# A change to a kernel

A Trainium2 kernel in Tile. Each change is traced through the code before it is run; then its result is given, and at the end why.

## The inputs

From the reference program:

~~~python
D_MODEL = 1024
BATCH = 1
SEQ = 256
DEPTH = 1
D_MIX = D_MODEL
HG_HEADS = 4
HG_DK = 128
HG_DV = 128
HG_WIDTH = HG_HEADS * HG_DV
HG_CHUNK = 64
SA_HEADS = 4
SA_HEAD_DIM = 64
SA_WIDTH = SA_HEADS * SA_HEAD_DIM
IDX_HEADS = 8
IDX_DIM = 32
IDX_TOPK_MAX = 256
IDX_TOPK_DIV = 4
Q_BLOCK = 128
CV_WIDTH = D_MIX - HG_WIDTH - SA_WIDTH
CV_WIDTH_FILTER = 31
D_FF = 4 * D_MODEL
N_MOD = 6
EPS = 1e-6
NEG_BIG = -1e30
TINY = 1e-30
IN_SIZES = (
    HG_HEADS * HG_DK,
    HG_HEADS * HG_DK,
    HG_WIDTH,
    HG_WIDTH,
    SA_WIDTH,
    SA_WIDTH,
    SA_WIDTH,
    IDX_HEADS * IDX_DIM,
    IDX_DIM,
    IDX_HEADS,
    2 * CV_WIDTH,
)
D_IN = sum(IN_SIZES)
DEPTH_2 = 2
CHUNK = 64
P_DIM = 256
MLA_HEADS = 8
MLA_NOPE = 64
MLA_ROPE = 32
MLA_V = 64
Q_LORA = 256
KV_LORA = 256
ROPE_BASE = 10000.0
SB_HEADS = 8
SB_DIM = 64
FOX_HEADS = 16
FOX_DIM = 64
D_FF_2 = ((-(-8 * D_MODEL // 3)) + 255) // 256 * 256
DEEPNORM_ALPHA = (2.0 * DEPTH_2) ** 0.25
N_EVEN = (DEPTH_2 + 1) // 2
def setup_inputs(seed=0):
    out = dict(first_inputs(seed))
    for name, value in second_inputs(seed + 1).items():
        if name != "x":
            out[name + "_2"] = value
    return out
def setup_inputs(seed=0):
    import zlib
    import numpy as np
    out = dict(_drawn_inputs(seed))
    spreads = {}
    factors = {'norm_mix_w': 5.028,
     'norm_mlp_w': 2.863,
     'hg_onorm_w': 8.0,
     'cv_b': 8.0,
     'cv_ln_w': 8.0,
     'cv_ln_b': 25.983,
     'a_q_norm_2': 8.0,
     'a_kv_norm_2': 8.0,
     'ple_b_gate_2': 8.0}
    for name, (base, spread) in spreads.items():
        noise = np.random.default_rng([zlib.crc32(name.encode()), seed]).standard_normal(out[name].shape)
        drawn = base * np.exp(spread * noise) if base else spread * noise
        out[name] = __import__('jax').numpy.asarray(drawn.astype(out[name].dtype))
    for name, factor in factors.items():
        out[name] = (out[name] * factor).astype(out[name].dtype)
    return out
~~~

## The kernel

This version passes the check below. Parts that the changes do not touch are left out, as marked.

~~~python
import math
from contextlib import ExitStack, contextmanager, nullcontext
from itertools import zip_longest
import numpy as np
import concourse.bass as bass
import concourse.tile as tile
from concourse import mybir
from concourse.masks import make_identity
F32 = mybir.dt.float32
F32R = mybir.dt.float32r
U8 = mybir.dt.uint8
AF = mybir.ActivationFunctionType
ALU = mybir.AluOpType
AX = mybir.AxisListType
PSUM = bass.MemoryType.PSUM
P = 128
T = 256
D = 1024
KT = 8
NEG = -1e30
TINY = 1e-30
ALPHA = 4.0 ** 0.25
N_MASK = 7
# ... lines 24 to 36 left out
class Net:
    def __init__(self, ctx, tc, a, out):
        self.ctx, self.tc, self.nc, self.a, self.out = ctx, tc, tc.nc, a, out
        self.const = ctx.enter_context(tc.tile_pool(name="const", bufs=1))
        self.wp = ctx.enter_context(tc.tile_pool(name="wp", bufs=1))
        self.xp = ctx.enter_context(tc.tile_pool(name="xp", bufs=1))
        self.sm = ctx.enter_context(tc.tile_pool(name="sm", bufs=4))
# ... lines 44 to 49 left out
        self.sides, self.active = [], []
        self.ends, self.extra_until, self.turn = {}, 0, 0
    def nm(self, s):
        self.uid += 1
        return f"{s}_{self.uid}"
    def ps(self, ring="ps"):
        ring = self.rings.get(ring, ring)
        return self.pp.tile([P, 512], F32, tag=ring, name=self.nm(ring), bufs=self.ring_bufs)
    def psum(self, bufs, rings={}):
        self.rings = rings
        return self.tc.tile_pool(name=self.nm("psum"), bufs=bufs, space=PSUM, reuse_waits="tile")
    def side_ps(self):
        return self.ps(self.side_ring)
    def small(self, shape, tag, bufs=4, dt=F32):
        return self.sm.tile(shape, dt, tag=tag, name=self.nm(tag), bufs=bufs)
    SPLITS, RAWS, PARTS, RAWS0, EXTRA = 5, 7, 7, 8, 3
    def mat(self, name, lead):
        m = self.a[name][lead]
        return m[0] if len(m.shape) == 3 else m
    def piece(self, name, lead, r0, r1, c0, c1, split=True):
        self.plan.append((name, lead, r0, r1, c0, c1, split))
    def _load(self, i):
        name, lead, r0, r1, c0, c1, _ = self.plan[i]
        nk, n = (r1 - r0) // P, c1 - c0
        if i < self.start_pieces and name == "ada_w":
            r = self.phase.tile([P, 1024], F32, tag="raw0", name=self.nm("raw0"), bufs=self.RAWS0)[:, :nk * n]
        else:
            r = self.wp.tile([P, 1024], F32, tag="raw", name=self.nm("raw"), bufs=self.RAWS)[:, :nk * n]
        self.nc.sync.dma_start(out=r.rearrange("p (k c) -> p k c", k=nk),
                               in_=self.mat(name, lead)[r0:r1, c0:c1].rearrange("(k p) c -> p k c", p=P))
        self.raws[i] = r
    def _split(self, i):
# ... lines 82 to 93 left out
        pool, sfx, bufs = self.wp, "", self.PARTS
# ... lines 95 to 98 left out
        hi = pool.tile([P, 1024], F32R, tag="whi" + sfx, name=self.nm("whi"), bufs=bufs)[:, :nk * n]
        lo = pool.tile([P, 1024], F32R, tag="wlo" + sfx, name=self.nm("wlo"), bufs=bufs)[:, :nk * n]
        self.split(hi, lo, r)
        self.ready[i] = cols(hi), cols(lo)
    def weight(self, *key):
        i = self.used
        assert self.plan[i][:6] == key, (self.plan[i], key)
        self.used += 1
        self.prefetch(i + 1 + self.ahead)
        return self.ready.pop(i)
    def prefetch(self, n):
        while True:
            if self.splitted < min(self.loaded, n):
                self._split(self.splitted)
                self.splitted += 1
            elif self.loaded < min(len(self.plan), max(self.splitted + self.RAWS, min(self.splitted + self.RAWS + self.RAWS0, self.start_pieces))):
                self._load(self.loaded)
                self.loaded += 1
            else:
                break
    def up_keys(self, name, lead, c0, n=256):
        if n <= P:
            return [(name, lead, 0, D, c0, c0 + n)]
        return [(name, lead, r, r + 512, c0, c0 + n) for r in (0, 512)]
    def down_keys(self, name, lead, r0, n=256, c=D):
        return [(name, lead, r, r + P, 0, c) for r in range(r0, r0 + n, P)]
    def plan_all(self, keys, split=True):
        for k in keys:
            self.piece(*k, split)
    def fetch(self, keys):
        parts = [self.weight(*k) for k in keys]
        return sum((p[0] for p in parts), []), sum((p[1] for p in parts), [])
    def up_w(self, *a, **k):
        return self.fetch(self.up_keys(*a, **k))
    def down_w(self, *a, **k):
        return self.fetch(self.down_keys(*a, **k))
    def split(self, hi, lo, src):
        self.last_hi = self.nc.scalar.copy(hi, src).ins
        self.nc.vector.tensor_tensor(lo, src, hi.bitcast(F32), op=ALU.subtract)
    @staticmethod
    def blocks(x, ks=range(KT)):
        return [x[0][:, k, :] for k in ks], [x[1][:, k, :] for k in ks]
    def ws(self, out, w, cols, x):
        wh, wl = w
        xh, xl = x
        mm = self.nc.tensor.matmul
        n = len(wh)
        for k in range(n):
            mm(out, wh[k][:, cols], xh[k], start=k == 0, stop=False)
            mm(out, wh[k][:, cols], xl[k], start=False, stop=False)
        for k in range(n):
            mm(out, wl[k][:, cols], xh[k], start=False, stop=k == n - 1)
    def as_(self, outs, x, ti, w, colss, st=True, sp=True):
        wh, wl = w
        xh, xl = x
        t = self.tsl(ti)
        mm = self.nc.tensor.matmul
# ... lines 156 to 163 left out
        return last.ins
    def rstd(self, out, var, eps, scale=1.0):
        nc = self.nc
        t = self.small([P, 1], "rs_t")
        nc.vector.tensor_scalar(t, var, scale, eps, op0=ALU.mult, op1=ALU.add)
        return nc.gpsimd.tensor_tensor(out, t, self.half, op=ALU.pow).ins
    def transpose_half(self, src, h, ring):
        p = self.ps(ring)
        for j in range(4):
            k = 4 * h + j
            self.nc.tensor.transpose(p[:, j * P:(j + 1) * P], src[:, k * P:(k + 1) * P], self.ident)
        return p.rearrange("p (k t) -> p k t", k=4)
    def tsl(self, ti):
        return slice(ti * P, (ti + 1) * P)
    def new_x(self):
        xh = self.xp.tile([P, KT, T], F32R, tag="xh", name=self.nm("xh"), bufs=2)
        xl = self.xp.tile([P, KT, T], F32R, tag="xl", name=self.nm("xl"), bufs=2)
        return xh, xl
    def square_sum(self, y):
        ss = self.small([P, 1], "n_ss")
        junk = self.big("xn", [P, D], bufs=2)
        self.nc.scalar.activation(out=junk, in_=y, func=AF.Square, accum_out=ss)
        return ss
    HALVES = (slice(0, 512), slice(512, D))
    def to_feature(self, src, ti, x, h, ring="ac"):
        ts, ks = self.tsl(ti), slice(4 * h, 4 * h + 4)
        p = self.transpose_half(src, h, ring)
        self.split(x[0][:, ks, ts], x[1][:, ks, ts], p)
# ... lines 192 to 244 left out
    def final_norm_tile(self, ti, x, g):
        rs = self.gated_residual(ti, 1)
        y = self.xtok[ti]
        for h in range(2):
            s = self.HALVES[h]
            self.nc.vector.scalar_tensor_tensor(y[:, s], y[:, s], rs, g[:, s], op0=ALU.mult, op1=ALU.mult)
            self.to_feature(y, ti, x, h)
    def load_vectors(self):
        nc, a = self.nc, self.a
        c = self.const
        self.ident = c.tile([P, P], F32, name="ident")
        make_identity(nc, self.ident)
        self.half = c.tile([P, 1], F32, name="half")
        nc.vector.memset(self.half, -0.5)
        self.ones = c.tile([P, P], F32, name="ones")
        nc.vector.memset(self.ones, 1.0)
        self.eps6 = c.tile([P, 1], F32, name="eps6")
        nc.vector.memset(self.eps6, 1e-6)
        self.sel = c.tile([P, P], F32, name="sel")
# ... lines 264 to 272 left out
    def group(self, items, name, queue):
        nc = self.nc
        rows = self.phase.tile([P, P], F32, tag="vrows", name=self.nm("vrows"), bufs=2)
# ... lines 276 to 283 left out
        def finish():
            p = self.ps()
            last = nc.tensor.transpose(p[:, :r], rows[:r, :], self.ident[:r, :r])
            t = self.const.tile([P, r], F32, name=name)
            nc.vector.tensor_copy(t, p[:, :r])
            for key, n in items:
                self.v[key] = t[:, pos[key]:pos[key] + n]
            return last.ins
        return finish
    def more_vectors(self):
# ... lines 294 to 296 left out
        cw = self.phase.tile([P, 256], F32, name="cvrows")
# ... lines 298 to 301 left out
        self.rope = c.tile([P, 2, 2, 16], F32, name="rope")
        nc.gpsimd.dma_start(out=self.rope.rearrange("p a b c -> p (a b c)"), in_=a["rope"])
        m32 = self.phase.tile([P, N_MASK * 64], mybir.dt.int32, name="m32")
        nc.gpsimd.dma_start(out=m32, in_=a["masks"])
        self.bf = c.tile([16, 1], F32, name="bf")
# ... lines 307 to 315 left out
        w4 = self.phase.tile([P, 64, 1], F32, name="cvw4")
        nc.vector.tensor_copy(w4.rearrange("p a b -> p (a b)"), p[:, :64])
        eye = self.phase.tile([P, 1, 32], F32, name="eye")
# ... lines 319 to 321 left out
        self.cvs = self.xp.tile([P, 64, 32], F32, tag="rows", name="cvs", bufs=1)
        nc.gpsimd.tensor_tensor(self.cvs, eye.to_broadcast([P, 64, 32]), w4.to_broadcast([P, 64, 32]), op=ALU.mult)
        self.mask = c.tile([P, N_MASK, 64], U8, name="masks")
        with self.tc.issue_after(self.last_f):
            nc.vector.tensor_copy(self.mask.rearrange("p a b -> p (a b)"), m32)
        self.mlamask = c.tile([P, 3 * P], F32, name="mlamask")
        nc.gpsimd.memset(self.mlamask, 0.0)
        self.carry = c.tile([P, 3 * P], F32, name="carry")
        nc.gpsimd.memset(self.carry, 1.0)
        for ti in range(2):
# ... lines 332 to 337 left out
        self.rep = c.tile([32, P], F32, name="rep")
# ... lines 339 to 342 left out
    def advance(self, n=1):
        for _ in range(n):
            while len(self.active) < self.depth and self.sides:
                self.active.append(self.sides.pop(0))
            if not self.active:
                return
            g = self.active.pop(0)
            try:
                next(g)
                self.active.append(g)
            except StopIteration:
                pass
    @staticmethod
    def together(*gens):
        for _ in zip_longest(*gens):
            pass
    def drain(self, left=0):
        while len(self.active) + len(self.sides) > left:
            self.advance()
            if not left:
                self.prefetch(min(self.splitted + 1, self.used + self.PARTS))
    def weave(self, main, steps, depth=2):
        self.depth = depth
        for _ in main:
            self.advance(steps)
    def up_units(self, w, x, p):
        for i in range(2):
            self.ws(p[:, i, :], w, slice(i * P, (i + 1) * P), x)
            if i == 0:
                yield
    def tok_units(self, w, x, p, n=256):
        for ti in range(2):
            self.as_([p[:, ti, :]], x, ti, w, [slice(0, n)])
            if ti == 0:
                yield
    def bank(self, n=256, ring="ps"):
        return self.ps(ring)[:, :2 * n].rearrange("p (c t) -> p c t", c=2)
    def big(self, tag, shape, dt=F32, bufs=1):
        return self.phase.tile(shape, dt, tag=tag, name=self.nm(tag), bufs=bufs)
    def ada(self):
        nc, c = self.nc, self.const
        cs = self.small([P, 8], "cs", bufs=1)
        nc.scalar.activation(out=cs, in_=self.v["c"], func=AF.Sigmoid)
        ca = self.small([P, 8], "ca", bufs=1)
        nc.vector.tensor_mul(ca, cs, self.v["c"])
        self.cb = c.tile([P, 8, 32], F32, name="cb")
        nc.vector.tensor_copy(self.cb, ca.unsqueeze(2).to_broadcast([P, 8, 32]))
        self.modc = c.tile([P, 4, 8], F32, name="modc")
    def plan_ada(self, m, q):
        self.plan_all(self.up_keys("ada_w", 0, m * D + q * 256), False)
# ... lines 393 to 415 left out
    def gate_bias(self, m):
        self.nc.scalar.dma_start(out=self.grow[:, m // 3, :],
                                 in_=self.a["ada_b"][0][m * D:(m + 1) * D].partition_broadcast(P))
    def load_tokens(self):
        self.xtok = []
        for ti in range(2):
            t = self.xp.tile([P, D], F32, tag="xtok", name=self.nm("xtok"), bufs=2)
            self.nc.scalar.dma_start(out=t, in_=self.a["x"][0][self.tsl(ti), :])
            self.xtok.append(t)
    def first_norm(self):
        nc = self.nc
        self.xt1 = self.big("xt", [P, KT, T])
        for ti in range(2):
            y = self.xtok[ti]
            rs = self.small([P, 1], "n_rs")
            self.norm_pow = self.rstd(rs, self.square_sum(y), 1e-6, 1.0 / D)
            xn = self.big("xn", [P, D], bufs=2)
            nc.vector.tensor_scalar(xn, y, rs, None, op0=ALU.mult)
            for h in range(2):
                nc.scalar.copy(self.xt1[:, 4 * h:4 * h + 4, self.tsl(ti)], self.transpose_half(xn, h, "ac"))
    def modulate(self, x, q):
        nc = self.nc
        xh, xl = x
        for k in (2 * q, 2 * q + 1):
            f = self.big("xf", [P, T], bufs=3)
            self.last_f = nc.vector.tensor_scalar(f, self.xt1[:, k, :], self.modc[:, 1, k:k + 1],
                                                  self.modc[:, 0, k:k + 1], op0=ALU.mult, op1=ALU.add).ins
            self.split(xh[:, k, :], xl[:, k, :], f)
    WARM = 12
    FIRST = [(2816, 296), (512, 512), (0, 512)]
    def plan_start(self):
        for m in (1, 0):
            self.plan_ada(m, 0)
        for q in range(4):
            for i, (c0, n) in enumerate(self.FIRST):
                if i < 2 and q < 3:
                    self.plan_ada(1 - i, q + 1)
                self.piece("w_in", 0, 256 * q, 256 * q + 256, c0, c0 + n)
        self.start_pieces = len(self.plan)
    def start(self):
        nc = self.nc
        z = self.zero
        banks = [[self.pp.tile([P, 512], F32, tag=f"first{i}_{j}", name=f"first{i}_{j}", bufs=1)
# ... lines 459 to 496 left out
    HP = 32 + T
# ... lines 498 to 500 left out
    ADAS = [(m, q) for m in (3, 4, 2, 5) for q in range(4)]
    def plan_mix1(self):
        ada = list(self.ADAS)
        for (kind, g, c0), n in zip(self.MIX1, self.ADA1):
            self.plan_all(self.up_keys("w_in", 0, c0))
            for _ in range(n):
                self.plan_ada(*ada.pop(0))
        assert not ada
    def lower_bound(self):
# ... lines 510 to 518 left out
        self.lb = self.const.tile([P, 4], F32, name="lb")
        nc.vector.tensor_tensor(self.lb, lbe, lbe, op=ALU.subtract)
        self.lb1 = self.const.tile([P, 4], F32, name="lb1m")
        nc.vector.tensor_scalar(self.lb1, self.lb, -1.0, 1.0, op0=ALU.mult, op1=ALU.add)
    def mix1_tiles(self):
        big = self.big
        t = self.t1 = type("Tiles", (), {})()
        t.mh, t.ml = self.new_x()
# ... lines 527 to 529 left out
        t.hp = big("hp", [P, 2, self.HP])
# ... lines 531 to 540 left out
        pair = lambda p: p.rearrange("p (c t) -> p c t", c=2)
# ... lines 542 to 558 left out
    def index_keys(self):
        nc, t = self.nc, self.t1
        p = self.ps("ac")
        nc.tensor.matmul(p[:, :T], self.rep, t.ikw[:32, :], start=True, stop=True)
        for ti in range(2):
            nc.tensor.transpose(p[:, T + ti * 40:T + ti * 40 + 40], t.ikw[:, self.tsl(ti)], self.ident[:40, :40])
        nc.scalar.copy(t.ik, p[:, :T])
        nc.vector.tensor_scalar(t.iw, p[:, T:T + 80].rearrange("p (a b) -> p a b", a=2)[:, :, 32:40], 8.0 ** -0.5,
                                None, op0=ALU.mult)
    def mix1(self, x):
        nc, big, t = self.nc, self.big, self.t1
# ... lines 570 to 599 left out
    def wait_for(self, *keys):
        while not all(k in self.got for k in keys):
            yield
    def convolve(self):
        nc, hp = self.nc, self.t1.hp
# ... lines 605 to 622 left out
        self.grow = self.xp.tile([P, 2, D], F32, tag="rows", name="grow", bufs=1)
# ... lines 624 to 627 left out
        nc, big = self.nc, self.big
        mh, ml, acc = self.t1.mh, self.t1.ml, self.cacc
# ... lines 630 to 650 left out
    def hgrn(self, g):
        nc, big, t = self.nc, self.big, self.t1
        f, kk, q, qp, vt, hg, mh, ml = t.hf, t.hk, t.hq, t.hqp, t.vt, t.hg, t.mh, t.ml
        hs = slice(2 * g, 2 * g + 2)
        at = big(f"hat{g}", [P, 4, 64])
        nc.gpsimd.memset(at, 0.0)
        def level(lv, kt, qt):
            p = self.side_ps()
            for h in range(2):
                for c in range(4):
                    ts = slice(64 * c, 64 * c + 64)
                    o = 64 * (c % 2)
                    r = 64 * (2 * h + c // 2)
                    nc.tensor.matmul(p[o:o + 64, r:r + 64], kt[:, 2 * g + h, ts], qt[:, 2 * g + h, ts],
                                     start=True, stop=True)
            nc.vector.copy_predicated(at, self.mask[:, lv:lv + 1, :].to_broadcast([P, 4, 64]),
                                      p[:, :256].rearrange("p (g i) -> p g i", g=4))
        level(0, kk, q)
# ... lines 669 to 672 left out
        for lv in range(6):
# ... lines 674 to 679 left out
            k4 = kv.rearrange("p (n two b) -> p n two b", two=2, b=b)
            nc.vector.tensor_tensor(q4[:, :, 1, :], q4[:, :, 1, :], tv[:, :, 0:1].to_broadcast([P, n, b]), op=ALU.mult)
            nc.vector.tensor_tensor(k4[:, :, 0, :], k4[:, :, 0, :], tv[:, :, 1:2].to_broadcast([P, n, b]), op=ALU.mult)
            nt = big(f"htot{g}_{lv % 2}", [P, 256 >> (lv % 2)])[:, :n]
            nc.vector.tensor_tensor(nt, tv[:, :, 0], tv[:, :, 1], op=ALU.mult)
            tot = nt
        t64 = tot.rearrange("p (h c) -> p h c", h=2)
        atf = f[:, hs, :].rearrange("p h (t i) -> p h t i", t=2)
        nc.gpsimd.memset(atf[64:128, :, :, 0:64], 0.0)
        at4 = at.rearrange("p (h t) i -> p h t i", h=2)
        nc.scalar.copy(atf[0:64, :, :, 0:64], at4[0:64])
        nc.scalar.copy(atf[64:128, :, :, 64:128], at4[64:128])
        p = self.side_ps()
        for h in range(2):
            for ti in range(2):
                r = 64 * (2 * h + ti)
                nc.tensor.matmul(p[0:64, r:r + 64], kk[:, 2 * g + h, P * ti:P * ti + 64],
                                 qp[:, 2 * g + h, P * ti + 64:P * ti + 128], start=True, stop=True)
        nc.scalar.copy(atf[0:64, :, :, 64:128], p[0:64, :256].rearrange("p (h t i) -> p h t i", h=2, t=2))
        yield
        nc.vector.tensor_tensor(qp[:, hs, 192:256], qp[:, hs, 192:256], t64[:, :, 2:3].to_broadcast([P, 2, 64]), op=ALU.mult)
        nc.vector.tensor_tensor(kk[:, hs, 0:64], kk[:, hs, 0:64], t64[:, :, 1:2].to_broadcast([P, 2, 64]), op=ALU.mult)
        for h in range(2):
            nc.tensor.matmul(p[:, 256 + P * h:256 + P * (h + 1)], kk[:, 2 * g + h, 0:P], qp[:, 2 * g + h, P:T],
                             start=True, stop=True)
        al = at.rearrange("p (h two) i -> p h (two i)", two=2)
        nc.scalar.copy(al, p[:, 256:].rearrange("p (h i) -> p h i", h=2))
        yield from self.wait_for(("hi", g), ("hg", g))
        o = q[:, hs, :]
        pv = self.bank(256, self.side_ring)
        for j in range(2):
            h = 2 * g + j
            vs = slice(P * h, P * (h + 1))
            nc.tensor.matmul(pv[:, j, 0:P], vt[:, 0, vs], atf[:, j, 0, :], start=True, stop=True)
            nc.tensor.matmul(pv[:, j, P:T], vt[:, 1, vs], atf[:, j, 1, :], start=True, stop=False)
            nc.tensor.matmul(pv[:, j, P:T], vt[:, 0, vs], al[:, j, :], start=False, stop=True)
        nc.scalar.copy(o, pv)
        rs = qp[:, hs, :]
        nc.scalar.activation(out=rs, in_=pv, func=AF.Square)
        yield
        p = self.side_ps()
        nc.tensor.matmul(p, self.ones, rs.rearrange("p h t -> p (h t)"), start=True, stop=True)
        r2 = kk[:, hs, :]
        nc.scalar.activation(out=r2, in_=p.rearrange("p (h t) -> p h t", h=2), func=AF.Ln, scale=1.0 / P, bias=self.eps6)
        nc.scalar.activation(out=r2, in_=r2, func=AF.Exp, scale=-0.5)
        for j in range(2):
            h = 2 * g + j
            nc.vector.scalar_tensor_tensor(o[:, j, :], o[:, j, :], self.v["hg_onorm_w"][:, h:h + 1], r2[:, j, :],
                                           op0=ALU.mult, op1=ALU.mult)
        nc.vector.tensor_mul(o, o, hg[:, hs, :])
        self.split(mh[:, hs, :], ml[:, hs, :], o)
    def dsa(self):
        nc, big, t = self.nc, self.big, self.t1
        iq, ik, iw, sq, sk, sv, mh, ml = t.iq, t.ik, t.iw, t.sq, t.sk, t.sv, t.mh, t.ml
        mask = big("dmask", [P, 3 * P])
        cols = (slice(0, P), slice(P, 3 * P))
        for ti in range(2):
            n = P * (ti + 1)
            sc = mask[:, cols[ti]]
            for h in range(8):
                r = 32 * (h % 4)
                p = self.side_ps()
                nc.tensor.matmul(p[:, :n], iq[r:r + 32, h // 4, self.tsl(ti)], ik[r:r + 32, :n], start=True, stop=True)
                rl = big("irl", [P, 256], bufs=2)
                nc.scalar.activation(out=rl[:, :n], in_=p[:, :n], func=AF.Relu, scale=32.0 ** -0.5)
                if h == 0:
                    nc.vector.tensor_scalar(sc, rl[:, :n], iw[:, ti, h:h + 1], None, op0=ALU.mult)
                else:
                    nc.vector.scalar_tensor_tensor(sc, rl[:, :n], iw[:, ti, h:h + 1], sc, op0=ALU.mult, op1=ALU.add)
                if h % 2:
                    yield
            nc.gpsimd.affine_select(out=sc, in_=sc, pattern=[[-1, n]], compare_op=ALU.is_ge, fill=NEG,
                                    base=ti * P, channel_multiplier=1)
            for r in range(8):
                m8 = self.small([P, 8], "m8", bufs=2)
                nc.vector.max(out=m8, in_=sc)
                nc.vector.match_replace(out=sc, in_to_replace=m8, in_values=sc, imm_value=-3e38)
                if r % 2:
                    yield
            nc.vector.tensor_scalar(sc, sc, -2e38, NEG, op0=ALU.is_gt, op1=ALU.mult)
            nc.gpsimd.affine_select(out=sc, in_=sc, pattern=[[-1, n]], compare_op=ALU.is_ge, fill=NEG,
                                    base=ti * P, channel_multiplier=1)
        yield from self.wait_for(("sv", 0))
        def logits(lg, p, j):
            nc.vector.scalar_tensor_tensor(lg, p, 0.125, mask, op0=ALU.mult, op1=ALU.add)
        for hp in range(2):
            yield from self.pair(lambda j: (sq[64 * j:64 * j + 64, hp, :], sk[64 * j:64 * j + 64, hp, :]), logits,
                                 lambda j, s: sv[:, s, 64 * (2 * hp + j):64 * (2 * hp + j) + 64], mh, ml, 4 + hp)
    COLS = (slice(0, P), slice(P, 3 * P))
    def scores(self, qk):
        p = self.side_ps()
        q, k = qk
        for ti in range(2):
            self.nc.tensor.matmul(p[:, self.COLS[ti]], q[:, self.tsl(ti)], k[:, :P * (ti + 1)], start=True, stop=True)
        return p[:, :3 * P]
    def softmax(self, lg):
        nc = self.nc
        pr = self.big("sm_p", [P, 3 * P], bufs=self.pbufs)
        mx = self.small([P, 2], "sm_m")
        su = self.small([P, 2], "sm_s")
        for ti in range(2):
            c = self.COLS[ti]
            nc.vector.tensor_reduce(mx[:, ti:ti + 1], lg[:, c], axis=AX.X, op=ALU.max, negate=True)
            nc.scalar.activation(out=pr[:, c], in_=lg[:, c], func=AF.Exp, bias=mx[:, ti:ti + 1],
                                 accum_out=su[:, ti:ti + 1])
        rc = self.small([P, 2], "sm_r")
        nc.vector.reciprocal(rc, su)
        for ti in range(2):
            c = self.COLS[ti]
            nc.vector.tensor_scalar(pr[:, c], pr[:, c], rc[:, ti:ti + 1], None, op0=ALU.mult)
        return pr
    def transposed(self, pr):
        nc = self.nc
        pt = self.side_ps()
        for b in range(3):
            nc.tensor.transpose(pt[:, b * P:(b + 1) * P], pr[:, b * P:(b + 1) * P], self.ident)
        st = self.big("av_t", [P, 3 * P], bufs=self.pbufs)
        nc.scalar.copy(st, pt[:, :3 * P])
        return st
    def values(self, sts, v, mh, ml, kt):
        nc = self.nc
        po = self.side_ps()
        o = [po[64 * j:64 * j + 64] for j in range(2)]
        for j in range(2):
            nc.tensor.matmul(o[j][:, 0:P], v(j, 0), sts[j][:, 0:P], start=True, stop=True)
        for j in range(2):
            nc.tensor.matmul(o[j][:, P:T], v(j, 0), sts[j][:, P:2 * P], start=True, stop=False)
        for j in range(2):
            nc.tensor.matmul(o[j][:, P:T], v(j, 1), sts[j][:, 2 * P:3 * P], start=False, stop=True)
        self.split(mh[:, kt, :], ml[:, kt, :], po[:, :T])
    def pair(self, qk, logits, v, mh, ml, kt, probs=None):
        ps = [self.scores(qk(j)) for j in range(2)]
        prs = []
        for j in range(2):
            if probs is None:
                lg = self.big("lg", [P, 3 * P], bufs=2)
                logits(lg, ps[j], j)
                prs.append(self.softmax(lg))
            else:
                prs.append(probs(ps[j]))
        yield
        sts = [self.transposed(pr) for pr in prs]
        yield
        self.values(sts, v, mh, ml, kt)
    def down(self, ti, xs, w, first, last):
        return self.as_(self.acc[ti], xs, ti, w, self.HALVES, st=first, sp=last)
    def new_acc(self):
        self.acc = [[self.ps("ac"), self.ps("ac")] for _ in range(2)]
    LATE = 2, 2
    def finish(self, ti):
        with self.tc.high_priority(offset=400):
            self.finish_tile(ti)
    def wout(self, name, ms, order, extra=None):
        self.new_acc()
        n = len(order)
        late = []
        for i, k in enumerate(order):
# ... lines 837 to 841 left out
            if i >= n - self.LATE[0]:
                late.append((xs, w))
            else:
                self.down(1, xs, w, i == 0, False)
        self.finish(0)
        with self.tc.issue_after(last):
# ... lines 848 to 850 left out
    def plan_wout(self, name, order):
        for k in order:
            self.plan_all(self.down_keys(name, 0, k * 256))
    def brows(self, *aps):
        t = self.xp.tile([P, 2, D], F32, tag="rows", name=self.nm("rows"), bufs=1)
        for k, ap in enumerate(aps):
            self.nc.scalar.dma_start(out=t[:, k, :], in_=ap.partition_broadcast(P))
        return [t[:, k, :] for k in range(len(aps))]
    def ff(self, n, up, name, lead):
        pend = []
        for c in range(n + 1):
            if c < n:
                cur = up(c)
            if c > 0:
# ... lines 865 to 868 left out
                if c > n - self.LATE[1]:
                    pend.append((prev, w))
                else:
                    self.down(1, prev, w, c == 1, False)
            prev = cur
        self.finish(0)
        with self.tc.issue_after(last):
            for i, (h, w) in enumerate(pend):
                self.down(1, h, w, False, i == len(pend) - 1)
        self.finish(1)
    def ff_split(self, t):
        h = self.big("ff_h", [P, 2, T], F32R, bufs=4)
        l = self.big("ff_l", [P, 2, T], F32R, bufs=4)
        self.split(h, l, t)
        return self.blocks((h, l), range(2))
    def up_pair(self, w, x):
        p = self.bank()
        for _ in self.up_units(w, x, p):
            pass
        return p
    def token_first(self, ws, x):
        ps = [self.bank() for _ in ws]
        for ti in range(2):
            for p, w in zip(ps, ws):
                self.as_([p[:, ti, :]], x, ti, w, [slice(0, 256)])
            yield ti, [p[:, ti, :] for p in ps]
    def ff_token_first(self, ts):
        out = []
        for t in ts:
            p = self.bank()
            for ti in range(2):
                for k in range(2):
                    self.nc.tensor.transpose(p[:, k, self.tsl(ti)], t[:, ti, k * P:(k + 1) * P], self.ident)
            out.append(self.ff_split(p))
        return out
    def mlp(self, x):
# ... lines 905 to 908 left out
        for ti, ps in self.token_first(ws, x):
# ... lines 910 to 913 left out
        def up(c):
            if c < 2:
                return first[c]
            p = self.up_pair(self.up_w("mlp_w1", 0, c * 256), x)
            r = self.big("ff_r", [P, 2, T], bufs=2)
            nc.scalar.activation(out=r, in_=p, func=AF.Relu)
            nc.vector.tensor_mul(r, r, p)
            return self.ff_split(r)
        self.ff(16, up, "mlp_w2", 0)
    def plan_mlp(self):
        for c in range(2):
            self.plan_all(self.up_keys("mlp_w1", 0, c * 256))
        for c in range(17):
            if 2 <= c < 16:
                self.plan_all(self.up_keys("mlp_w1", 0, c * 256))
            if c > 0:
                self.plan_all(self.down_keys("mlp_w2", 0, (c - 1) * 256))
# ... lines 931 to 935 left out
        for ti, (p1, p3) in self.token_first(ws, x):
# ... lines 937 to 939 left out
        def up(c):
            if c == 0:
                return first[0]
            p1 = self.up_pair(self.up_w("ffn_w1_2", i, c * 256), x)
            r = self.big("ff_r", [P, 2, T], bufs=2)
            nc.scalar.activation(out=r, in_=p1, func=AF.Silu)
            p3 = self.up_pair(self.up_w("ffn_w3_2", i, c * 256), x)
            nc.vector.tensor_mul(r, r, p3)
            return self.ff_split(r)
        self.ff(11, up, "ffn_w2_2", i)
    def plan_swiglu(self, i):
        for c in range(12):
            if c < 11:
                for n in ("ffn_w1_2", "ffn_w3_2"):
                    self.plan_all(self.up_keys(n, i, c * 256))
            if c > 0:
                self.plan_all(self.down_keys("ffn_w2_2", i, (c - 1) * 256))
    MIX2 = [("sbv", 0, 1568), ("cq", 0, 0), ("kv", 0, 256), ("kr", 0, 512), ("sbq", 0, 544), ("sbk", 0, 1056),
            ("uq", 0, 0), ("sbq", 1, 800), ("ukv", 0, 0), ("sbk", 1, 1312), ("sbv", 1, 1824)]
    def plan_mix2(self):
        for kind, g, c0 in self.MIX2:
            if kind == "uq":
                self.plan_all(self.down_keys("a_w_uq_2", 0, 0, c=768))
            elif kind == "ukv":
                self.plan_all(self.down_keys("a_w_ukv_2", 0, 0))
            else:
                self.plan_all(self.up_keys("a_w_in_2", 0, c0, 32 if kind == "kr" else 256))
    def latent_tile(self, p, ti, cn):
        nc = self.nc
        ss = self.small([P, 1], "n_ss")
        nc.scalar.activation(out=cn[:, ti, :], in_=p, func=AF.Square, accum_out=ss)
        rs = self.small([P, 1], "n_rs")
        self.rstd(rs, ss, 1e-6, 1.0 / 256)
        nc.vector.tensor_scalar(cn[:, ti, :], p, rs, None, op0=ALU.mult)
    def latent(self, cn, gain, tag):
        nc, big = self.nc, self.big
        pt = self.bank(256, "ac")
        for ti in range(2):
# ... lines 978 to 989 left out
        for ti in range(2):
# ... lines 991 to 1001 left out
    def mix2(self, x):
        nc, big = self.nc, self.big
        mh, ml = self.ms = self.new_x()
        x = self.blocks(x)
        W = "a_w_in_2"
# ... lines 1007 to 1014 left out
        for ti, (pv, pq) in self.token_first(ws, x):
# ... lines 1016 to 1019 left out
        for kind, g, c0 in self.MIX2[2:]:
# ... lines 1021 to 1045 left out
            if kind == "kr":
                w = self.up_w(W, 0, c0, 32)
                p = self.ps()
                self.ws(p[:32, :T], w, slice(0, 32), x)
                krf = big("krf", [32, T])
                nc.scalar.copy(krf, p[:32, :T])
                for ti in range(2):
                    nc.tensor.transpose(p[:, T + 32 * ti:T + 32 * ti + 32], krf[:, self.tsl(ti)], self.ident[:32, :32])
                kr = big("kr", [P, 2, 1, 32])
                nc.scalar.copy(kr.rearrange("p a o b -> p (a o b)"), p[:, T:T + 64])
                krr = big("krr", [P, 2, 1, 32])
                self.rotate(krr, kr, 1)
                for ti in range(2):
                    nc.vector.tensor_copy(ktk[:, ti, :, 64:96], krr[:, ti].to_broadcast([P, 8, 32]))
                yield
                continue
            w = self.up_w(W, 0, c0)
            p = self.bank()
            yield from (self.up_units if kind in ("sbq", "sbk") else self.tok_units)(w, x, p)
            hs = slice(2 * g, 2 * g + 2)
            if kind == "kv":
                cn = big("lat", [P, 2, 256], bufs=2)
# ... lines 1068 to 1070 left out
            elif kind == "sbq":
                nc.scalar.activation(out=sq[:, hs, :], in_=p, func=AF.Copy, scale=0.125)
            elif kind == "sbk":
                nc.scalar.copy(sk[:, hs, :], p)
            else:
                nc.scalar.copy(sv[:, :, 256 * g:256 * (g + 1)], p)
            if (kind, g) in (("sbk", 0), ("sbv", 1)):
                for hp in (2 * g, 2 * g + 1):
                    self.sides.append(self.sb_pair(hp, sq, sk, sv, mh, ml))
            yield
    def mla_pair(self, hp, qt, ktk, va, mh, ml):
        nc, big = self.nc, self.big
        sc = 96.0 ** -0.5
        hT = []
        for j in range(2):
            pt = self.side_ps()
            for i, src in enumerate((qt, ktk)):
                for ti in range(2):
                    nc.tensor.transpose(pt[:96, i * T + ti * P:i * T + ti * P + P], src[:, ti, 2 * hp + j, :], self.ident)
            t = big("hT", [96, 2, T], bufs=3)
            nc.scalar.copy(t, pt[:96].rearrange("p (i t) -> p i t", i=2))
            hT.append(t)
        yield
        def logits(lg, p, j):
            nc.vector.scalar_tensor_tensor(lg, p, sc, self.mlamask, op0=ALU.mult, op1=ALU.add)
        yield from self.pair(lambda j: (hT[j][:, 0, :], hT[j][:, 1, :]), logits, lambda j, s: va[:, s, 2 * hp + j, :],
                             mh, ml, hp)
    def sb_pair(self, hp, sq, sk, sv, mh, ml):
        nc, big = self.nc, self.big
        def probs(z):
            e = big("sb_e", [P, 3 * P], bufs=2)
            nc.scalar.activation(out=e, in_=z, func=AF.Abs)
            nc.scalar.activation(out=e, in_=e, func=AF.Exp, scale=-1.0)
            nc.scalar.activation(out=e, in_=e, func=AF.Ln, bias=1.0)
            nc.vector.scalar_tensor_tensor(e, z, 0.0, e, op0=ALU.max, op1=ALU.add)
            cu = big("lg", [P, 3 * P], bufs=2)
            nc.vector.tensor_tensor_scan(cu[:, ::-1], self.carry[:, ::-1], e[:, ::-1], 0.0, op0=ALU.mult, op1=ALU.add)
            nc.vector.tensor_tensor(cu, z, cu, op=ALU.subtract)
            pr = big("sm_p", [P, 3 * P], bufs=self.pbufs)
            nc.scalar.activation(out=pr, in_=cu, func=AF.Exp)
            for c in (0, 2 * P):
                nc.gpsimd.affine_select(out=pr[:, c:c + P], in_=pr[:, c:c + P], pattern=[[-1, P]],
                                        compare_op=ALU.is_gt, fill=0.0, base=0, channel_multiplier=1)
            return pr
        yield from self.pair(lambda j: (sq[64 * j:64 * j + 64, hp, :], sk[64 * j:64 * j + 64, hp, :]), None,
                             lambda j, s: sv[:, s, 64 * (2 * hp + j):64 * (2 * hp + j) + 64], mh, ml, 4 + hp, probs)
    def plan_mix3(self):
        W = "c_w_in_2"
        for g in range(2):
            self.plan_all(self.up_keys(W, 0, 2048 + 256 * g))
        self.plan_all(self.up_keys(W, 0, 3072, 16))
        for g in range(4):
            for b in (0, 1024) + ((2048,) if g > 1 else ()):
                self.plan_all(self.up_keys(W, 0, b + 256 * g))
    def mix3(self, x):
        nc, big = self.nc, self.big
        W = "c_w_in_2"
        mh, ml = self.ms = self.new_x()
        x = self.blocks(x)
        ws = [self.up_w(W, 0, 2048 + 256 * g) for g in range(2)]
        vs = [big("fxv", [P, 2, 256], bufs=3) for g in range(2)]
        for ti, ps in self.token_first(ws, x):
            for v, p in zip(vs, ps):
                nc.scalar.copy(v[:, ti, :], p)
        w = self.up_w(W, 0, 3072, 16)
        p = self.ps()
        self.ws(p[:16, :T], w, slice(0, 16), x)
        u = big("fx_u", [16, T])
        nc.vector.tensor_scalar(u, p[:16, :T], self.bf, None, op0=ALU.add)
        e = big("fx_e", [16, T])
        nc.scalar.activation(out=e, in_=u, func=AF.Abs)
        nc.scalar.activation(out=e, in_=e, func=AF.Exp, scale=-1.0)
        nc.scalar.activation(out=e, in_=e, func=AF.Ln, bias=1.0)
        nc.vector.scalar_tensor_tensor(u, u, 0.0, e, op0=ALU.min, op1=ALU.subtract)
        dc = big("fx_d", [16, T])
        nc.vector.memset(e, 1.0)
        nc.vector.tensor_tensor_scan(dc, e, u, 0.0, op0=ALU.mult, op1=ALU.add)
        dtok = big("fx_dt", [P, 2, 16])
        nd = big("fx_nd", [P, 16, T])
        def decays():
            p = self.ps("ac")
            for ti in range(2):
                nc.tensor.transpose(p[:, 16 * ti:16 * ti + 16], dc[:, self.tsl(ti)], self.ident[:16, :16])
            nc.vector.tensor_copy(dtok, p[:, :32].rearrange("p (a b) -> p a b", a=2))
            nc.vector.tensor_scalar(dc, dc, -1.0, None, op0=ALU.mult)
            nc.gpsimd.dma_start(out=nd[0:1, :, :], in_=dc)
            nc.gpsimd.partition_broadcast(nd.rearrange("p h t -> p (h t)"), nd[0:1].rearrange("p h t -> p (h t)"))
        for g in range(4):
            q = big("fxq", [P, 2, T], bufs=2)
            k = big("fxk", [P, 2, T], bufs=2)
            if g > 1:
                vs.append(big("fxv", [P, 2, 256], bufs=3))
            for i, t in enumerate((q, k) + ((vs[g],) if g > 1 else ())):
                w = self.up_w(W, 0, 1024 * i + 256 * g)
                p = self.bank()
                yield from (self.tok_units if i == 2 else self.up_units)(w, x, p)
                if i == 0:
                    nc.scalar.activation(out=t, in_=p, func=AF.Copy, scale=0.125)
                else:
                    nc.scalar.copy(t, p)
                if g == 0 and i == 0:
                    decays()
                yield
            for hp in range(2):
                self.sides.append(self.fox_pair(2 * g + hp, hp, q, k, vs[g], nd, dtok, mh, ml))
            if g >= 1:
                self.drain(2)
    def fox_pair(self, kt, hp, q, k, v, nd, dtok, mh, ml):
        nc, big = self.nc, self.big
        def logits(lg, p, j):
            h = 2 * kt + j
            db = big("fx_db", [P, 3 * P], bufs=2)
            for ti in range(2):
                c = self.COLS[ti]
                nc.gpsimd.tensor_scalar(db[:, c], nd[:, h, :P * (ti + 1)], dtok[:, ti, h:h + 1], None, op0=ALU.add)
            for c in (0, 2 * P):
                nc.gpsimd.affine_select(out=db[:, c:c + P], in_=db[:, c:c + P], pattern=[[-1, P]],
                                        compare_op=ALU.is_ge, fill=NEG, base=0, channel_multiplier=1)
            nc.vector.tensor_tensor(lg, p, db, op=ALU.add)
        yield from self.pair(lambda j: (q[64 * j:64 * j + 64, hp, :], k[64 * j:64 * j + 64, hp, :]), logits,
                             lambda j, s: v[:, s, 64 * (2 * hp + j):64 * (2 * hp + j) + 64], mh, ml, kt)
    def ple_proj(self, xs, w):
        out = []
        for ti in range(2):
            o = self.big("ple_o", [P, D], bufs=2)
            for s in self.HALVES:
                p = self.ps()
                self.as_([p], xs, ti, w, [s])
                self.nc.scalar.copy(o[:, s], p)
            out.append(o)
        return out
    def plan_ple(self, i):
        for c in range(4):
            self.plan_all(self.up_keys("ple_w_gate_2", i, c * 256))
    def ple(self, x, i, pp, row):
        nc, big = self.nc, self.big
        last = i == 1
        x = self.blocks(x)
        if not last:
            nx = self.new_x()
        for h in range(2):
            ws = [self.up_w("ple_w_gate_2", i, 512 * h + 256 * c) for c in range(2)]
            for ti in range(2):
                s = self.HALVES[h]
                y = self.xtok[ti]
                p = self.ps()
                for c in range(2):
                    self.as_([p[:, 256 * c:256 * (c + 1)]], x, ti, ws[c], [slice(0, 256)])
                t = big("ff_r", [P, 512], bufs=2)
                nc.vector.tensor_add(t, p, row[:, s])
# ... lines 1221 to 1223 left out
                if last:
                    nc.sync.dma_start(out=self.out[0][self.tsl(ti), s], in_=y[:, s])
                else:
                    self.to_feature(y, ti, nx, h)
        return None if last else nx
    @contextmanager
    def more_parts(self, name):
        self.extra_until, self.ahead = self.ends[name], self.SPLITS + self.EXTRA
        yield
        self.extra_until, self.ahead = 0, self.SPLITS
    def new_phase(self, name):
        return self.tc.tile_pool(name=name, bufs=1, reuse_waits="tile")
    def sigmoid_tables(self):
        self.tc.keep_in_program_order(self.nc.scalar.preload_act_table_set("sigmoid_and_others"))
    def exp_log_tables(self):
        self.tc.keep_in_program_order(self.nc.scalar.preload_act_table_set("natural_log_exp_and_others"))
# ... lines 1240 to 1259 left out
def run_block1(n):
# ... lines 1261 to 1280 left out
    n.drain()
    ms = n.t1.mh, n.t1.ml
    mix.__exit__(None, None, None)
    with n.new_phase("mlp") as n.phase, n.more_parts("mlp"):
        fg = n.big("fg", [P, D])
        n.nc.scalar.dma_start(out=fg, in_=n.a["final_norm_w"].partition_broadcast(P))
        x = n.new_x()
        n.finish_tile = lambda ti: n.mlp_norm_tile(ti, x)
        n.wout("w_out", ms, [3, 2, 0, 1])
        y = []
        def finish(ti):
            if not y:
                y.append(n.new_x())
            n.final_norm_tile(ti, y[0], fg)
        n.finish_tile = finish
# ... lines 1296 to 1317 left out
        def finish(ti):
            if not y:
                y.append(n.new_x())
            n.ln_tile(ti, y[0], *rows2)
# ... lines 1322 to 1324 left out
def body(tc, a, out):
    with ExitStack() as ctx:
        n = Net(ctx, tc, a, out)
        plan(n)
        x = run_block1(n)
        x = run_layer(n, 0, x)
        run_layer(n, 1, x)
_INS = ['x', 'c', 'ada_w', 'ada_b', 'norm_mix_w', 'norm_mlp_w', 'w_in', 'hg_lb_logits', 'hg_onorm_w', 'cv_w', 'cv_b',
# ... lines 1333 to 1335 left out
_OUTS = [((1, 256, 1024), 'float32')]
def kernel(**inputs):
# ... lines 1338 to 1348 left out
    for name, arr in named.items():
        arrays[f"in_{name}_dram"] = arr
        args[name] = nc.dram_tensor(f"in_{name}_dram", arr.shape, _mybir.dt.from_np(arr.dtype), kind="ExternalInput").ap()
    outs = []
    for i, (shape, dtype) in enumerate(_OUTS):
        dt = _mybir.dt.from_np(_np.dtype(dtype))
        outs.append(nc.dram_tensor(f"out_{i}_dram", shape, dt, kind="ExternalOutput").ap())
# ... lines 1356 to 1361 left out
~~~

## The check

Each version is built for the chip and then run in the instruction-level simulator with its race detector on. The run must end, and the outputs must be finite and agree with the reference within bounds. A version can fail by a data race, a semaphore race, a deadlock, NaN or inf, wrong values, a read of memory that it has not written, or a refusal by the build. The simulator fills memory that was never written with NaN and refuses most reads of bytes that still belong to an earlier tile. Tile gives a tile its slot at its first write; tiles of one tag take their slots in the order in which the code first writes them, while other ready work may be reordered; a deadlock over slots is found when the kernel is built.

## Change 1, to the kernel above

~~~diff
--- before.py
+++ after.py
@@ -766,11 +766,13 @@
             yield from self.pair(lambda j: (sq[64 * j:64 * j + 64, hp, :], sk[64 * j:64 * j + 64, hp, :]), logits,
                                  lambda j, s: sv[:, s, 64 * (2 * hp + j):64 * (2 * hp + j) + 64], mh, ml, 4 + hp)
     COLS = (slice(0, P), slice(P, 3 * P))
-    def scores(self, qk):
+    def scores(self, q, k, bias=None):
         p = self.side_ps()
-        q, k = qk
+        mm = self.nc.tensor.matmul
+        if bias:
+            mm(p[:, :3 * P], *bias, start=True, stop=False)
         for ti in range(2):
-            self.nc.tensor.matmul(p[:, self.COLS[ti]], q[:, self.tsl(ti)], k[:, :P * (ti + 1)], start=True, stop=True)
+            mm(p[:, self.COLS[ti]], q[:, self.tsl(ti)], k[:, :P * (ti + 1)], start=not bias, stop=ti == 1 or not bias)
         return p[:, :3 * P]
     def softmax(self, lg):
         nc = self.nc
@@ -808,7 +810,7 @@
             nc.tensor.matmul(o[j][:, P:T], v(j, 1), sts[j][:, 2 * P:3 * P], start=False, stop=True)
         self.split(mh[:, kt, :], ml[:, kt, :], po[:, :T])
     def pair(self, qk, logits, v, mh, ml, kt, probs=None):
-        ps = [self.scores(qk(j)) for j in range(2)]
+        ps = [self.scores(*qk(j)) for j in range(2)]
         prs = []
         for j in range(2):
             if probs is None:
@@ -1146,15 +1148,26 @@
         nc.vector.memset(e, 1.0)
         nc.vector.tensor_tensor_scan(dc, e, u, 0.0, op0=ALU.mult, op1=ALU.add)
         dtok = big("fx_dt", [P, 2, 16])
-        nd = big("fx_nd", [P, 16, T])
+        nd = big("fx_nd", [P, 3 * P], F32R)
+        nc.vector.memset(nd.bitcast(F32), 0.0)
+        pick = big("fx_pick", [P, 16], F32R)
+        nc.vector.memset(pick.bitcast(F32), 0.0)
+        for r in (0, 32):
+            nc.vector.tensor_copy(pick[r:r + 32, :], self.ident[r:r + 32, r:r + 16])
+        causal = big("fx_causal", [P, 3 * P])
+        nc.gpsimd.memset(causal, 0.0)
+        for c in (0, 2 * P):
+            nc.gpsimd.affine_select(out=causal[:, c:c + P], in_=causal[:, c:c + P], pattern=[[-1, P]],
+                                    compare_op=ALU.is_ge, fill=NEG, base=0, channel_multiplier=1)
         def decays():
             p = self.ps("ac")
             for ti in range(2):
                 nc.tensor.transpose(p[:, 16 * ti:16 * ti + 16], dc[:, self.tsl(ti)], self.ident[:16, :16])
             nc.vector.tensor_copy(dtok, p[:, :32].rearrange("p (a b) -> p a b", a=2))
-            nc.vector.tensor_scalar(dc, dc, -1.0, None, op0=ALU.mult)
-            nc.gpsimd.dma_start(out=nd[0:1, :, :], in_=dc)
-            nc.gpsimd.partition_broadcast(nd.rearrange("p h t -> p (h t)"), nd[0:1].rearrange("p h t -> p (h t)"))
+            hi = nd[0:16, P:3 * P]
+            nc.scalar.activation(out=hi, in_=dc, func=AF.Copy, scale=-1.0)
+            nc.vector.scalar_tensor_tensor(nd[32:48, P:3 * P], dc, -1.0, hi.bitcast(F32), op0=ALU.mult, op1=ALU.subtract)
+            nc.vector.tensor_copy(nd[:, 0:P], nd[:, P:2 * P])
         for g in range(4):
             q = big("fxq", [P, 2, T], bufs=2)
             k = big("fxk", [P, 2, T], bufs=2)
@@ -1172,23 +1185,19 @@
                     decays()
                 yield
             for hp in range(2):
-                self.sides.append(self.fox_pair(2 * g + hp, hp, q, k, vs[g], nd, dtok, mh, ml))
+                self.sides.append(self.fox_pair(2 * g + hp, hp, q, k, vs[g], nd, pick, causal, dtok, mh, ml))
             if g >= 1:
                 self.drain(2)
-    def fox_pair(self, kt, hp, q, k, v, nd, dtok, mh, ml):
-        nc, big = self.nc, self.big
+    def fox_pair(self, kt, hp, q, k, v, nd, pick, causal, dtok, mh, ml):
         def logits(lg, p, j):
-            h = 2 * kt + j
-            db = big("fx_db", [P, 3 * P], bufs=2)
             for ti in range(2):
                 c = self.COLS[ti]
-                nc.gpsimd.tensor_scalar(db[:, c], nd[:, h, :P * (ti + 1)], dtok[:, ti, h:h + 1], None, op0=ALU.add)
-            for c in (0, 2 * P):
-                nc.gpsimd.affine_select(out=db[:, c:c + P], in_=db[:, c:c + P], pattern=[[-1, P]],
-                                        compare_op=ALU.is_ge, fill=NEG, base=0, channel_multiplier=1)
-            nc.vector.tensor_tensor(lg, p, db, op=ALU.add)
-        yield from self.pair(lambda j: (q[64 * j:64 * j + 64, hp, :], k[64 * j:64 * j + 64, hp, :]), logits,
-                             lambda j, s: v[:, s, 64 * (2 * hp + j):64 * (2 * hp + j) + 64], mh, ml, kt)
+                self.nc.vector.scalar_tensor_tensor(lg[:, c], p[:, c], dtok[:, ti, 2 * kt + j:2 * kt + j + 1], causal[:, c],
+                                                    op0=ALU.add, op1=ALU.add)
+        def qk(j):
+            r, h = slice(64 * j, 64 * j + 64), 2 * kt + j
+            return q[r, hp, :], k[r, hp, :], (pick[:, h:h + 1].to_broadcast([P, P]), nd)
+        yield from self.pair(qk, logits, lambda j, s: v[:, s, 64 * (2 * hp + j):64 * (2 * hp + j) + 64], mh, ml, kt)
     def ple_proj(self, xs, w):
         out = []
         for ti in range(2):
~~~

### Trace

1. The diff, hunk by hunk.
- `scores`: takes `q, k, bias`. With a bias, one matmul writes `p[:, :384]` of a side PSUM bank with `start=True`; the two score matmuls then use `start=not bias`.
- `pair`: unpacks `*qk(j)`.
- `mix3` set-up: `nd` becomes [128, 384] F32R, zeroed. New tiles are `pick` [128, 16] F32R (zeroed, two copies from `ident`) and `causal` [128, 384] F32 (GpSimd memset, two `affine_select`).
- `decays`: the DMA and `partition_broadcast` go. ScalarE writes `nd[0:16, 128:384]`, VectorE writes `nd[32:48, 128:384]` and `nd[:, 0:128]`.
- `fox_pair`: `fx_db` goes. `logits` is two `scalar_tensor_tensor` from PSUM; `qk` adds `(pick[:, h:h+1].to_broadcast([P, P]), nd)`.

2. Callers without bias. `dsa`, `mla_pair` and `sb_pair` return two-element tuples, so `bias=None`. `start=not bias` is True, and `ti == 1 or not bias` is True for both trips. Their flags equal the old ones.

3. Contents of `pick`. r=0: `pick[0:32, :] = ident[0:32, 0:16]`, a 1 at (h, h) for h in 0..15, zeros on rows 16..31. r=32: `pick[32:64, :] = ident[32:64, 32:48]`, a 1 at (32+h, h). Rows 64..127 keep the memset zeros. Input and output of each copy start on the same partition, 0 or 32. Column h has ones on rows h and 32+h; h = 2*kt + j runs from 0 (kt=0, j=0) to 15 (kt=7, j=1), inside 16 columns.

4. Contents of `nd`. Is any byte read before it is written? `nc.vector.memset(nd.bitcast(F32), 0.0)` covers all 128 × 384. `decays()` is called at `g == 0 and i == 0`, before the first `self.sides.append(self.fox_pair(...))`, so every read is traced after the writes. `hi` = −dc rounded to the output type. The next line computes (dc × −1) − hi, the remainder, into rows 32..47. The copy `nd[:, 0:P] ← nd[:, P:2P]` has disjoint columns, so the overlap hazard of the two-port mode cannot arise. Columns then read: 0..127 keys 0..127, 128..383 keys 0..255, matching `COLS`.

5. Operands of the remainder instruction. Its two SBUF inputs, `dc` [16, 256] and `hi`, both start at partition 0; the output starts at 32. The Trainium skill, "VectorE: DVE Perf Modes", says the back end compares the start partitions of the SBUF inputs, and that the hang needs two inputs in different quadrants. Both inputs sit in quadrant 0, and the scalar is the immediate −1.0. The output starts on a quadrant boundary and covers 16 partitions. That closes the hang and the input refusal.

6. Values. Bias matmul: out[m, n] = Σ_k pick[k, h] · nd[k, n] = nd[h, n] + nd[32+h, n] = −dc[h, key n] for every m. All other rows multiply finite values by zero. `logits` gives (p + dtok) + causal = q·k − dc[key] + dc[query] + mask, the same sum as the old `p + db`. `dc` is no longer negated in place, and `dtok` came from the un-negated `dc` before as well. `causal` uses the old `affine_select` arguments on a zero tile: blocks at columns 0 and 256 are masked, and block 128..255 stays 0. Masked entries reach about −1e30, finite, and the diagonal is kept, so each row maximum is finite.

7. PSUM written-bits. Does accumulation hold within one bank? The bias matmul has M=128, so `start=True` clears the bits of the whole bank on four quadrants and sets columns 0..383; 384 ≤ 512. Trip ti=0 writes columns 0..127 with `start=False`: bits set, adds. Trip ti=1 writes columns 128..383 with `start=False, stop=True`: adds. No other `start=True` touches this tile. The Trainium skill, "PSUM — Partial Sum Buffer", says matmuls start and complete in program order and that the last flag has no effect. The arithmetic is sound if the writes do not overlap in time.

8. Neighbours on TensorE. The bias matmul contracts over partitions 0..127: `pick` and `nd` are full height. The score matmuls contract over `slice(64*j, 64*j+64)`: K=64, array rows 0..63 for j=0 and 64..127 for j=1. All three write the same bank. Do they form different row tiles writing one bank? The PSUM page states that different row tiles may not access one bank at once, and measures the collision for row tiles of one tiling mode. Within one tile `p`, both score matmuls share the same rows. The bias uses all rows, which include the score matmul's rows, so this is a full-array matmul followed by a half-array one, not two disjoint row tiles. For j=0 and j=1, each `scores` call takes its own `side_ps()` tile, hence its own bank. The Trainium skill does not say how a full-array write followed by a 64-row write into one bank behaves; a bank conflict report here is possible, not shown.

9. Types in the bias matmul. Both operands are F32R, a matching pair like those in `ws`. The group then continues with F32 operands; the accumulator is fp32 in both cases. The memsets go through `bitcast(F32)` views of F32R tiles, so rows 16..31 and 48..127 of `nd` columns 128..383, and rows 64..127 of `pick`, reach the matmul written as F32 zeros. Zero needs no rounding, but whether the build demands an F32R-typed producer for such operands the Trainium skill does not say. The stationary operand has step 0 over 128 columns; it names one element per partition repeatedly, as a read, inside the tile. Both points stay open as refusal risks.

10. Operands of `logits`. One PSUM tensor input `p[:, c]`, one SBUF tensor `causal[:, c]`, one SBUF pointer scalar `dtok[:, ti, h:h+1]`; all start at partition 0. Only one tensor input comes from PSUM. Only VectorE reads the bank, after the matmuls, through Tile's tracked dependency. `dtok` is written in `decays()` before any pair exists.

11. Slots and removed waits. `nd`, `pick` and `causal` each have their own tag with one tile, so no slot cycle forms. `nd` is first written at set-up now, with nothing to wait for beyond the pool's space. Dropping `fx_db` and the DMA removes waits only on data no longer used. Each pair still takes two score banks, two transpose banks and one value bank. The score matmuls now depend on `decays()`, whose "ac" bank is freed by the `dtok` copy and needs nothing from the pairs. Ring sizes are set in `run_block1`, in lines which are left out.

12. Space. Removed: 16 KiB (`nd`) plus 2 × 1536 B. Added: 1536 + 64 + 1536 B. The phase pool shrinks.

13. Weighing. No certain fault appears: coverage, indices, flags and values close in steps 3 to 7. Ranked by when they would be met: a build refusal over the F32-written zeros in F32R tiles or the step-0 stationary operand (possible), then a bank conflict between the K=128 and K=64 writes (possible). The riskiest access is the accumulation onto the bias, closed by `mm(p[:, :3 * P], *bias, start=True, stop=False)` covering all 384 columns first. The forecast is a pass, with moderate confidence.

Verdict before the run: it passes the check (chance of passing: 57 in 100).

### Result

The version passed the check.

## Why change 1 passed

A near version failed with a data race:

~~~text
PsumBankConflict: PSUM bank conflict (core 0): PE WRITE(ac_1419_8359) and the earlier PE WRITE(ac_1419_8359) both use PSUM bank 2, partitions 0-31, and nothing orders them: the earlier instruction is PE instruction #5102 and engine PE is only synchronized with PE instructions through #5074. PSUM collision: two Tensor Engine matmuls from different row tiles (stationary operands at SBUF partitions 0 and 64, tiling mode 64x128) write the same PSUM bank quadrant (partitions 0-127 and 0-127) without ordering. The PE array runs different row tiles of one tiling mode concurrently; on trn2 this is NRT error 1004 (PSUM_COLLISION) at 4 or more fp32 columns per matmul and silently wrong sums at 1-2 col [cut]
~~~

From that version to this one:

~~~diff
--- before.py
+++ after.py
@@ -1149,7 +1149,8 @@
         nc.vector.tensor_tensor_scan(dc, e, u, 0.0, op0=ALU.mult, op1=ALU.add)
         dtok = big("fx_dt", [P, 2, 16])
-        nd = big("fx_nd", [64, 3 * P], F32R)
+        nd = big("fx_nd", [P, 3 * P], F32R)
         nc.vector.memset(nd.bitcast(F32), 0.0)
-        pick = big("fx_pick", [64, 16], F32R)
+        pick = big("fx_pick", [P, 16], F32R)
+        nc.vector.memset(pick.bitcast(F32), 0.0)
         for r in (0, 32):
             nc.vector.tensor_copy(pick[r:r + 32, :], self.ident[r:r + 32, r:r + 16])
@@ -1196,5 +1197,5 @@
         def qk(j):
             r, h = slice(64 * j, 64 * j + 64), 2 * kt + j
-            return q[r, hp, :], k[r, hp, :], (pick[:, h:h + 1].to_broadcast([64, P]), nd)
+            return q[r, hp, :], k[r, hp, :], (pick[:, h:h + 1].to_broadcast([P, P]), nd)
         yield from self.pair(qk, logits, lambda j, s: v[:, s, 64 * (2 * hp + j):64 * (2 * hp + j) + 64], mh, ml, kt)
     def ple_proj(self, xs, w):
~~~

The weakest place is the score bank in `scores`, where the new bias matmul and the two score matmuls write one PSUM tile. For odd heads the score operands are `q[r, hp, :]` with `r = slice(64, 128)`, a 64-row tile at partition 64.

In the near version `pick` and `nd` had 64 partitions, so the bias matmul was a 64-row tile at partition 0. The message reports this shape: "stationary operands at SBUF partitions 0 and 64, tiling mode 64x128", both writing bank 2, partitions 0-127, unordered. It names a tile and not lines, so the pair is likely the bias and an odd head's score matmul.

The rule comes from the message and agrees with the Trainium skill, "PSUM — Partial Sum Buffer": different row tiles of one tiling mode run concurrently and collide on one bank quadrant.

Here `nd = big("fx_nd", [P, 3 * P], F32R)` and `to_broadcast([P, P])` make the bias a 128-row matmul, outside the 64x128 mode. `nc.vector.memset(pick.bitcast(F32), 0.0)` is what makes rows 64..127 of `pick` readable; omitting it is not run. Before the change, both matmuls into a score bank shared one row tile. The chip's handling of a 128-row write followed by a 64-row write is not run.

The trace in hindsight. Step 8 decided it: "a full-array matmul followed by a half-array one, not two disjoint row tiles", the point where the near version differs. Steps 3 and 4 closed the unwritten-read risk through the two memsets.

The result settles three doubts for the build and the simulator, not for the chip: the F32-written zeros in F32R tiles, the step-0 stationary operand (both step 9), and the 128-row and 64-row writes into one bank (step 8).

Step 11 rested on left-out lines for ring sizes. That the "ac" bank of `decays()` needs nothing from the fox pairs follows from the printed order, since `decays()` is called before the first `fox_pair` is appended; the near message shows a tile named `ac_1419_8359`, so scores likely share that ring.

To carry over. When a matmul is added to a PSUM tile that other matmuls write, list each one's contraction partition range and tiling mode: two 64-row operands at partitions 0 and 64, in one tiling mode, writing one bank quadrant need ordering or separate tiles. If an operand is padded to 128 rows instead, check who writes the padded rows of both operands.
